# A change to a kernel

A Trainium2 kernel in raw Bass. Each change is traced through the code before it is run; then its result is given, and at the end why.

## The inputs

From the reference program:

~~~python
D_MODEL = 1024
BATCH = 1
SEQ = 2048
DEPTH = 1
DEC_BATCH = 8
DEC_SEQ = 1
PAST_LEN = 16384
PAGE_SIZE = 128
ML_HEADS = 4
ML_DK = D_MODEL // 8
ML_DV = D_MODEL // 8
ML_WIDTH = ML_HEADS * ML_DV
ML_QK_WIDTH = ML_HEADS * ML_DK
ML_CHUNK = 128
CM_HEADS = 4
CM_HEAD_DIM = D_MODEL // 8
CM_WIDTH = CM_HEADS * CM_HEAD_DIM
CM_CHUNK = 128
MIX_WIDTH = ML_WIDTH + CM_WIDTH
IN_SIZES = (ML_QK_WIDTH, ML_QK_WIDTH, ML_WIDTH, ML_WIDTH, ML_HEADS, ML_HEADS, CM_WIDTH, CM_WIDTH)
N_IN = sum(IN_SIZES)
D_FF = -(-8 * D_MODEL // (3 * 256)) * 256
N_MOD = 6
EPS = 1e-6
kernel_name = "hybrid_mlstm_chunkmlp_decode_step"
_drawn_inputs = setup_inputs
def setup_inputs(seed: int = 0) -> dict:
    key = jax.random.key(seed)
    ks = jax.random.split(key, 24)
    f = jnp.float32
    nrm = lambda k_, s: jax.random.normal(k_, s, f)
    inp = {}
    inp['x_prompt'] = nrm(ks[0], (BATCH, SEQ, D_MODEL))
    inp['x_sample'] = nrm(ks[1], (DEC_BATCH, DEC_SEQ, D_MODEL))
    inp['c_prompt'] = nrm(ks[2], (BATCH, D_MODEL))
    inp['c_sample'] = nrm(ks[3], (DEC_BATCH, D_MODEL))
    inp['state_mlstm_C'] = 0.5 * nrm(ks[4], (DEPTH, DEC_BATCH, ML_HEADS, ML_DV, ML_DK))
    inp['state_mlstm_n'] = 0.5 * nrm(ks[5], (DEPTH, DEC_BATCH, ML_HEADS, ML_DK))
    inp['state_mlstm_m'] = nrm(ks[6], (DEPTH, DEC_BATCH, ML_HEADS))
    inp['w_ada'] = nrm(ks[7], (DEPTH, D_MODEL, N_MOD * D_MODEL)) * D_MODEL ** -0.5
    inp['b_ada'] = 0.02 * nrm(ks[8], (DEPTH, N_MOD * D_MODEL))
    inp['g_norm1'] = 1.0 + 0.05 * nrm(ks[9], (DEPTH, D_MODEL))
    inp['w_in'] = nrm(ks[10], (DEPTH, D_MODEL, N_IN)) * D_MODEL ** -0.5
    f_bias = jnp.broadcast_to(jnp.linspace(3.0, 6.0, ML_HEADS, dtype=f), (DEPTH, ML_HEADS))
    i_bias = 0.1 * nrm(ks[11], (DEPTH, ML_HEADS))
    inp['b_gate'] = jnp.concatenate([i_bias, f_bias + 0.05 * nrm(ks[12], (DEPTH, ML_HEADS))], axis=-1)
    inp['g_mlstm_head'] = 1.0 + 0.05 * nrm(ks[13], (DEPTH, ML_HEADS, ML_DV))
    inp['ln_v_g'] = 1.0 + 0.05 * nrm(ks[14], (DEPTH, CM_HEADS, CM_HEAD_DIM))
    inp['ln_v_b'] = 0.02 * nrm(ks[15], (DEPTH, CM_HEADS, CM_HEAD_DIM))
    inp['w_s'] = nrm(ks[16], (DEPTH, CM_HEADS, CM_CHUNK, CM_CHUNK)) * CM_CHUNK ** -0.5
    inp['b_s'] = 1.0 + 0.1 * nrm(ks[17], (DEPTH, CM_HEADS, CM_CHUNK))
    inp['w_out'] = nrm(ks[18], (DEPTH, MIX_WIDTH, D_MODEL)) * MIX_WIDTH ** -0.5
    inp['g_norm2'] = 1.0 + 0.05 * nrm(ks[19], (DEPTH, D_MODEL))
    inp['w_gate_up'] = nrm(ks[20], (DEPTH, D_MODEL, 2 * D_FF)) * D_MODEL ** -0.5
    inp['w_down'] = nrm(ks[21], (DEPTH, D_FF, D_MODEL)) * D_FF ** -0.5
    inp['g_final'] = 1.0 + 0.05 * nrm(ks[22], (D_MODEL,))
    return inp
def setup_inputs(seed=0):
    import zlib
    import numpy as np
    out = dict(_drawn_inputs(seed))
    spreads = {}
    factors = {'g_mlstm_head': 4.37, 'ln_v_b': 2.856}
    for name, (base, spread) in spreads.items():
        noise = np.random.default_rng([zlib.crc32(name.encode()), seed]).standard_normal(out[name].shape)
        drawn = base * np.exp(spread * noise) if base else spread * noise
        out[name] = __import__('jax').numpy.asarray(drawn.astype(out[name].dtype))
    for name, factor in factors.items():
        out[name] = (out[name] * factor).astype(out[name].dtype)
    return out
~~~

## The kernel

This version passes the check below. Parts that the changes do not touch are left out, as marked.

~~~python
from contextlib import ExitStack
import concourse.bass as bass
from concourse import mybir
F32 = mybir.dt.float32
F32R = mybir.dt.float32r
BF16 = mybir.dt.bfloat16
ALU = mybir.AluOpType
ACT = mybir.ActivationFunctionType
AX = mybir.AxisListType
P = 128
D = 1024
KT = D // P
SEQ = 2048
BLK = 512
NBLK = SEQ // BLK
TT = BLK // P
# ... lines 17 to 23 left out
DFF = 2816
FT = DFF // P
# ... lines 26 to 37 left out
S_DOWN = S_UP + 2 * FT
OUT_Q = KT // 2
DOWN_Q = FT // 2
N_DOWN = 2 * DOWN_Q
QM = FT // 2
HB = BLK // 2
PIECES = ((0, 4), (4, 8), (8, QM))
SEVEN_K = ((0, 2), (2, 4), (4, 6), (6, 8), (8, 9), (9, QM))
# ... lines 46 to 55 stand in the diff
       20, "CMS", "CU0", 21, "CU1", "ML", 22, "CU2", 23, "CU3"]
SAMPLES = {2: ("SG", "SV"), 3: ("SW",), 4: ("SD",), 6: ("SC",), 7: ("C0", "C1"), 8: ("C2", "C3"),
# ... lines 58 to 61 left out
N_ADA = NMOD * D // BLK
# ... lines 63 to 65 left out
N_TH_IN = 7
# ... lines 67 to 70 left out
    def __init__(self, sem, per=0, before=0):
        self.sem, self.per, self.before = sem, per, before
    def at(self, blk, n):
        return blk * self.per + (self.before + n)
def hybrid_step(nc, x_prompt, x_sample, c_prompt, c_sample, state_C, state_n, state_m, w_ada, b_ada,
# ... lines 76 to 79 left out
    with ctx:
        base = 16896
        def place(name, shape, dt, at):
            return nc.alloc_sbuf_tensor_at(name, shape, dt, offset=base + at)
# ... lines 84 to 95 left out
        xn = place("xn", [P, KT, TT, P], F32, HL)
# ... lines 97 to 99 left out
        x_sb, X = new("x_sb", [P, TT, D], F32)
        x1, X1 = new("x1", [P, TT, D], F32)
        work, WK = new("work", [P, 4, BLK], F32)
# ... lines 103 to 105 left out
        raw2, _ = new("raw2", [P, KT, P], F32)
        kb = 1024
# ... lines 108 to 122 left out
        quad = place("quad", [P, QM, 4, HB], F32, U)
        part = place("part", [P, QM, 4, HB], F32R, U + 44 * kb)
# ... lines 125 to 136 stand in the diff
        k_tm = place("k_tm", [P, H, P], F32, X1 + 6 * kb + 128)
        col = place("col", [P, TT, P], F32, X1 + 8 * kb + 128)
        RT = place("RT", [P, BLK], F32, X1 + 10 * kb + 128)
        R1 = place("R1", [P, BLK], F32, X1 + 12 * kb + 128)
        CN, _ = new("CN", [P, H, PN], F32)
# ... lines 142 to 151 left out
        ident, _ = new("ident", [P, P], F32)
# ... lines 153 to 169 left out
        WD, _ = new("WD", [P, TT, H], F32)
        dd, _ = new("dd", [P, 4, H], F32)
        SS, _ = new("SS", [P, TT, H], F32)
# ... lines 173 to 175 left out
        MV, _ = new("MV", [P, TT, H, 2], F32)
# ... lines 177 to 229 left out
        for n, w in (("g", 8), ("pg", 8), ("bg", 8), ("nA", 4), ("e", 4), ("l", 4), ("lf", 4), ("mi", 4), ("m", 4),
                     ("m0", 4), ("em", 4), ("qk", 4), ("nq", 4), ("den", 4), ("den2", 4), ("quant", 16),
# ... lines 232 to 236 left out
        assert base + top[0] <= 229344, top[0]
        gt1 = place("gt1", [P, D], F32, U)
# ... lines 239 to 245 stand in the diff
        T = bank[2:4]
        SP_, EP_, N1, N2 = bank[4:8]
        def two_banks(first, step):
            return banks[:, first:first + step + 1:step, 0:2 * PN].rearrange("p b (h e) -> p b h e", e=PN)
        PV, QC, KV = two_banks(4, 2), two_banks(5, 2), two_banks(2, 1)
        s_gu = N1[:, 0:FT * 2 * NB].rearrange("p (i u b) -> p i u b", u=2, b=NB)
# ... lines 252 to 254 left out
        NT_BANK = [SP_, EP_, N1, N2]
        FIRST_NORM_BANK = [EP_, G[0], SP_, N1, N2, T[0], G[1], T[1]]
        UP_NORM_BANK = [G[0], SP_, EP_, N1, N2, T[0], T[1], G[1]]
        OUT_BANK = [G[0], T[0], T[1], G[1]]
        DOWN_BANK = [T[0], T[1], G[0], G[1]]
        SEVEN_BANK = {P1: T, P2: T, P5: G, P6: (N1, N2), P7: T, P3: G, P4: T}
        sems = {}
        def sem(name):
            if name not in sems:
                sems[name] = ctx.enter_context(nc.semaphore(name))
            return sems[name]
# ... lines 266 to 285 left out
        def signal(name, per, before=0):
            return Signal(sem(name), per, before)
        raw_in = [signal(f"raw_in{i}", 16 * (S_DOWN // 2 + 1)) for i in range(2)]
        sev_in = [signal(f"sev_in{i}", 16 * (NSEV // 3 - (i < 2))) for i in range(3)]
# ... lines 290 to 296 stand in the diff
        lo_done = signal("lo_done", NSLAB)
        slab_used = signal("slab_used", NSLAB, 1)
        evac = signal("evac", N_WIN + FT, 1)
        silu_done = signal("silu_done", FT, 1)
        gated = signal("gated", FT, 1)
        act_hi_done = signal("act_hi_done", FT)
        act_ready = signal("act_ready", FT)
        tile_ps = signal("tile_ps", 2 * (TT - 1))
# ... lines 305 to 311 stand in the diff
        ms = signal("ms", TT + 2, 1)
# ... lines 313 to 318 left out
        h32 = signal("h32", 2 * KT, KT)
        h_ready = signal("h_ready", 2 * KT, KT + 2)
# ... lines 321 to 364 left out
        def sev_product(n):
            prod, w = divmod(n, len(SEVEN_K))
            return prod, SEVEN_K[w], w == 0, w == len(SEVEN_K) - 1
        def sev_end(prod):
            return S_DOWN + len(SEVEN_K) * (prod + 1)
# ... lines 370 to 382 stand in the diff
        ada_v = w_ada[0].rearrange("(k p) n -> p k n", p=P)
# ... lines 384 to 388 left out
        down_v = w_down[0].rearrange("(k p) n -> p k n", p=P)
# ... lines 390 to 409 left out
        def _(sp):
            sp.dma_start(xs[0:NB, :], c_sample).then_inc(sem("c_in"), 16)
            sp.dma_start(xs[NB:R, :], c_prompt).then_inc(sem("cp_in"), 16)
            sp.dma_start(mod0[:, :], b_ada[:, 0:N_ADA0 * BLK].broadcast_to([R, N_ADA0 * BLK]))\
# ... lines 414 to 416 left out
            def load(blk, s, src, nk):
                if blk is not None:
                    sp.wait_ge(lo_done.sem, lo_done.at(blk, s - 1))
                sp.dma_start(raw[:, s % 2, 0:nk, :], src).then_inc(raw_in[s % 2].sem, 16)
# ... lines 421 to 427 stand in the diff
                if n < 2:
                    sp.wait_ge(lo_done.sem, lo_done.at(blk, S_DOWN + n - 1))
                    done = raw_in[n]
                else:
# ... lines 432 to 442 stand in the diff
                sp.dma_start(pairs(raw, s % 2), view[:, 2 * q:2 * q + 2, j * BLK:(j + 1) * BLK])\
                    .then_inc(raw_in[s % 2].sem, 16)
            def gate_row(done, dst, n, c0, c1):
                sp.dma_start(dst, gate_rows[n:n + 1, c0:c1].broadcast_to([P, c1 - c0])).then_inc(done.sem, 16)
            load_in(None, 0)
            load_in(None, 1)
            def sample_loads(s):
                if s == 3:
                    sp.wait_ge(sem("proj_out"), 16 * N_TH_IN)
                    for dst, src in ((proj[:, 0:GATE0], proj_rows[:, 0:GATE0]), (proj[:, GATE0:], proj_rows[:, U0:]),
                                     (sm["pg"][:, :], proj_rows[:, GATE0:U0])):
                        sp.dma_start(dst, src).then_inc(sem("proj_in"), 16)
                    for dst, src, single in ((sm["bg"][:, :], b_gate.broadcast_to([NB, 2 * H]), False),
# ... lines 456 to 459 left out
                        sp.dma_start(dst, src, allow_slow_non_contiguous=single).then_inc(sem("state_in"), 16)
                if s == 6:
                    sp.wait_ge(*once("vo_ps"))
                    for i, src in enumerate((ln_g, ln_b)):
                        sp.dma_start(lnrow[:, i, :], src.rearrange("o h e -> o (h e)").broadcast_to([NB, HW]))                            .then_inc(sem("srow_in"), 16)
# ... lines 465 to 473 left out
            def window_loads(blk, last=False):
                for s in range(2, N_WIN):
# ... lines 476 to 481 left out
                    if s == MAX_ROWS_AT + 1:
                        sp.wait_ge(max_out.sem, max_out.at(blk, 16))
                        for c in range(TT):
                            sp.dma_start(decay[:, c], max_rows[:, c * P:(c + 1) * P].unsqueeze(0)
                                         .broadcast_to([P, H, P])).then_inc(decay_in.sem, 16)
            def sp_block(blk):
                window_loads(blk)
                for n in range(N_OUT):
                    j, q = divmod(n, OUT_Q)
                    load_pair(blk, S_OUT + n, out_v, q, j)
                    if n == 0:
# ... lines 493 to 513 stand in the diff
                    sp.dma_start(raw[:, s, :, :], in_v[:, :, c:c + P]).then_inc(raw_in[s].sem, 16)
            def sp_last(blk):
# ... lines 516 to 524 left out
                for n in range(N_OUT):
                    j, q = divmod(n, OUT_Q)
                    load_pair(S_OUT + n, out_v, q, j)
                    if n == 0:
                        sp.wait_ge(sem("gates_out"), 64)
                        sp.wait_ge(b_done.sem, b_done.at(blk, TT))
                        gate_row(gt1_in, gt1[:, :], 0, 0, D)
                        sp.wait_ge(out_read.sem, out_read.at(blk, 0))
# ... lines 533 to 538 left out
                for n in range(N_DOWN):
                    j, q = divmod(n, DOWN_Q)
                    load_pair(S_DOWN + n, down_v, q, j)
                    if n == DOWN_Q + 4:
                        sp.wait_ge(out_read.sem, out_read.at(blk, 3 * TT))
# ... lines 544 to 548 left out
            for i in range(TT):
                sp.wait_ge(sem("y_row"), i + 1)
                sp.wait_ge(y_left.sem, y_left.at(NBLK - 1, i + 1))
                sp.dma_start(y_last[:, i, :], x1[:, i, :]).then_inc(sem("y_rows_out"), 16)
            sp.wait_ge(sem("y_rows_out"), 16 * TT)
        @block.gpsimd
        def _(pool):
            pool.memset(half[:, :], -0.5).then_inc(sem("z_ident"), 1)
            pool.memset(ident[:, :], 0.0).then_inc(sem("z_ident"), 1)
# ... lines 558 to 567 left out
            def power(done, out, src, width, rows):
                pool.tensor_tensor(out, src, half[0:rows, 0:width], ALU.pow).then_inc(done, 1)
# ... lines 570 to 572 left out
            def root(blk, n):
                pool.wait_ge(ms.sem, ms.at(blk, MEANS[n]))
                power(rs.sem, rrt[:, :], msq[:, :], TT, P)
            def tile_root(blk, i):
                pool.wait_ge(ms.sem, ms.at(blk, i + 1))
                t = i % TT
                power(rs.sem, rrt[:, t:t + 1], msq[:, t:t + 1], 1, P)
            pool.sem_inc(x1_free.sem, 1)
# ... lines 581 to 587 left out
            for m, ts in ((0, (4, 5)), (1, (10, 11))):
                for t in ts:
                    pool.wait_ge(thin_ev.sem, thin_ev.at(0, t + 1))
                    pool.dma_start(gate_rows[m:m + 1, t % 2 * BLK:(t % 2 + 1) * BLK], mod_rows(t)[NB:R, :])\
                        .then_inc(sem("gates_out"), 16)
# ... lines 593 to 610 left out
            def samples_mixing():
# ... lines 612 to 624 left out
                pool.tensor_tensor(by_head(lnrow[:, 0, :]), by_head(q8), each_head(sm["bs0"][:, :]), ALU.add).then_inc(done, 1)
# ... lines 626 to 676 stand in the diff
                    samples_state()
# ... lines 678 to 708 left out
                    state_out()
# ... lines 710 to 724 stand in the diff
                        pool.tensor_tensor(x1[:, i, 0:BLK], x1[:, i, 0:BLK], g_fin[:, 0:BLK], ALU.mult)\
# ... lines 726 to 731 left out
                else:
# ... lines 733 to 737 left out
                    pool.sem_inc(x1_free.sem, 1)
# ... lines 739 to 754 left out
        def _(act):
            def fetch(name, dst, src, single=False):
                act.dma_start(dst, src, allow_slow_non_contiguous=single).then_inc(sem(name), 16)
# ... lines 758 to 768 left out
            def squares(blk, n, x_tiles, c0=0, c1=D, part=0, rows=range(TT)):
                if n >= 0:
                    act.wait_ge(ms.sem, ms.at(blk, MEANS[n - 1]))
                before = {-1: -TT, 0: 0, 1: 2 * TT, 2: 3 * TT}[n] + part * TT
                for i in rows:
                    if n >= 0 or i > 0:
                        act.wait_ge(squared.sem, squared.at(blk, before + i))
                    act.activation((up_junk if n == 0 else junk)[:, c0:c1], x_tiles[:, i, c0:c1], ACT.Square,
                                   accum_out=ssum[:, part, i:i + 1]).then_inc(squared.sem, 1)
# ... lines 778 to 781 left out
            def load_ada(t):
                act.wait_ge(thin_used.sem, max(t - 1, N_ADA0))
                act.dma_start(thin_stage(t), ada_v[:, :, t * BLK:(t + 1) * BLK]).then_inc(thin_in[t % 4].sem, 16)
                if t >= N_ADA0 + 4:
                    act.wait_ge(sem("modT_ps"), t - 6)
                    act.wait_ge(sem("gates_out"), 32)
# ... lines 788 to 842 left out
            def split_hi_seven(blk, n):
                (m0, m1), (src, dst, _) = sev_product(n)[1], sev_slot(n)
# ... lines 845 to 851 stand in the diff
                act.wait_ge(raw_in[s].sem, raw_in[s].at(blk, 16 * (S_DOWN // 2 + 2)))
                act.wait_ge(slab_used.sem, slab_used.at(blk, NSLAB - 2 + s))
                act.activation(w_hi[:, s], raw[:, s], ACT.Copy).then_inc(hi_done.sem, 1)
            def first_product_out(blk):
                act.wait_ge(gated.sem, gated.at(blk, FT))
                for i in range(2):
                    if i == 0:
                        act.wait_ge(prod_ps.sem, prod_ps.at(blk, 1))
                    else:
                        act.wait_ge(slab_used.sem, slab_used.at(blk, sev_end(P1)))
                    act.activation(work[:, 2 + i], SEVEN_BANK[P1][i], ACT.Copy).then_inc(u_set.sem, 1)
# ... lines 863 to 869 stand in the diff
            def scale_right(blk, rows):
                act.wait_ge(rs.sem, rs.at(blk, MEANS[1]))
                for i in rows:
                    act.activation(xn[:, KT // 2:KT, i, :],
                                   x_sb[:, i, BLK:D].rearrange("p (k e) -> p k e", e=P), ACT.Copy,
                                   scale=rrt[:, i:i + 1]).then_inc(right_scaled.sem, 1)
# ... lines 876 to 882 stand in the diff
            def mix_slab(blk, s):
# ... lines 884 to 921 left out
            def act_block(blk, last, first=False):
                for step in PRE + MIX:
                    if isinstance(step, int):
                        if first and step == N_WIN // 2:
                            act.wait_ge(sem("gates_out"), 64)
# ... lines 927 to 1014 left out
                for n in range(0 if last else NSEV):
# ... lines 1016 to 1021 left out
                    prod, w = divmod(n, len(SEVEN_K))
# ... lines 1023 to 1077 left out
        def _(ve):
# ... lines 1079 to 1081 left out
            def link(ins):
                at["n"] += 1
                ins.then_inc(chain.sem, 1)
                if at["blk"] is None:
                    ve.wait_ge(chain.sem, at["n"])
                else:
                    ve.wait_ge(chain.sem, chain.at(at["blk"], at["n"]))
# ... lines 1089 to 1155 left out
            def thin_in_rows(t):
# ... lines 1157 to 1160 left out
                row = thin_rows(t)[:, 0:n]
# ... lines 1162 to 1171 left out
            def middle_columns():
                ve.wait_ge(sem("modT_ps"), 7)
                ps = turned(SP_, 2, 5)
# ... lines 1175 to 1405 left out
            def vs_center(blk):
                v = vs_tm[:, :, :, :].rearrange("p c h e -> p (c h) e")
                mean = MV[:, :, :, 0].rearrange("p c h -> p (c h)")
                ve.tensor_tensor(v, v, each_head(mean), ALU.subtract).then_inc(lnv_done.sem, 1)
# ... lines 1410 to 1439 left out
            def out_tiles(blk, j):
# ... lines 1441 to 1444 left out
                for i in range(TT):
                    tile_ready(blk, 0, j, i, S_OUT + (j + 1) * OUT_Q)
                    link(ve.tensor_tensor(x1[:, i, cols], OUT_BANK[i][:, :], gt1[:, cols], ALU.mult))
                    ve.sem_inc(out_read.sem, 1)
                    ve.tensor_tensor(x1[:, i, cols], x1[:, i, cols], x_sb[:, i, cols], ALU.add)\
                        .then_inc(zadd.sem, 1)
# ... lines 1451 to 1454 left out
            def down_tiles(blk, j, ending=False):
                cols = slice(j * BLK, (j + 1) * BLK)
                ve.wait_ge(gt2_in.sem, gt2_in.at(blk, 16 * (j + 1)))
                if ending:
                    ve.wait_ge(sem("s_read"), N_OUT + 2 * FT + N_DOWN)
                    ve.tensor_copy(s_ev[:, :], SP_[:, :]).then_inc(sem("s_evict"), 1)
                    left_mean(blk, 3 * TT)
                for i in range(TT):
                    tile_ready(blk, 1, j, i, S_DOWN + (j + 1) * DOWN_Q)
                    ve.wait_ge(zadd.sem, zadd.at(blk, (2 + j) * TT + i))
                    link(ve.tensor_tensor(work[:, 0], DOWN_BANK[i][:, :], work[:, 1], ALU.mult))
                    ve.sem_inc(out_read.sem, 1)
                    ve.tensor_tensor(x1[:, i, cols], x1[:, i, cols], work[:, 0], ALU.add)\
                        .then_inc(zadd.sem, 1)
# ... lines 1469 to 1476 left out
            def split_lo_seven(blk, n):
                (m0, m1), (src, hi, lo) = sev_product(n)[1], sev_slot(n)
                ve.wait_ge(hi_done.sem, hi_done.at(blk, S_DOWN + n + 1))
                src, hi, lo = (sev_flat(t, m1 - m0) for t in (src, hi, lo))
                ve.tensor_tensor(lo, src, hi.bitcast(F32), ALU.subtract).then_inc(lo_done.sem, 1)
            def product_ready(blk, prod, i):
                if i == 0:
# ... lines 1484 to 1504 stand in the diff
                    ve.wait_ge(u_set.sem, u_set.at(blk, i + 1))
                    ve.tensor_tensor(work[:, 2 + i], work[:, 2 + i], SEVEN_BANK[P6][i], ALU.add).then_inc(sev_read.sem, 1)
                for i in range(2):
# ... lines 1508 to 1519 stand in the diff
                    rows_11(blk)
                elif n == sev_end(P6) - S_DOWN:
# ... lines 1522 to 1533 stand in the diff
                    ve.scalar_tensor_tensor(out=x1[:, i, BLK:D], in0=x1[:, i, BLK:D], scalar=rrt[:, i:i + 1],
                                            in1=g_fin[:, BLK:D], op0=ALU.mult, op1=ALU.mult).then_inc(sem("y_row"), 1)
# ... lines 1536 to 1557 left out
            def sample_residual(ps, turned, gate, src, out):
                ve.wait_ge(sem("s_turn"), turned)
                ps = ps[:, 0:KT * NB].rearrange("p (k b) -> p k b", b=NB)
# ... lines 1561 to 1563 left out
            def sample_mean(n):
                ve.wait_ge(sem("s_sum_ps"), n)
                ps = EP_[:, KT * NB:] if n == 1 else N2
# ... lines 1567 to 1588 left out
            def ve_block(blk, last, first=False):
# ... lines 1590 to 1660 left out
                def gate_tile(i, m=None, kappa=0):
                    split_lo(blk, S_UP + 1, j=i * 2)
# ... lines 1663 to 1668 stand in the diff
                        out = quad[:, bass.ds(m, 1), kappa::2, :].rearrange("p o t e -> p (o t) e")
                        ve.tensor_tensor(out, both(work[:, 2]), both(G[1][:, :]), ALU.mult).then_inc(gated.sem, 1)
                        ve.wait_ge(act_hi_done.sem, act_hi_done.at(blk, 1) + i)
# ... lines 1672 to 1677 stand in the diff
                    ve.tensor_tensor(act_lo[:, bass.ds(i, 1), :], work[:, 3:4, :],
                                     act_hi[:, bass.ds(i, 1), :].bitcast(F32), ALU.subtract)\
                        .then_inc(act_ready.sem, 1)
                if first:
                    for i in range(2 * N_TH_IN):
                        gate_tile(i, i // 2, i % 2)
                        if i % 2 == 1 and i > 1:
                            thin_in_rows(TH_IN + i // 2 - 1)
                    thin_in_rows(TH_IN + N_TH_IN - 1)
                if last:
# ... lines 1688 to 1696 stand in the diff
                    ve.tensor_copy(C_end[:, :, :], heads(EP_))
# ... lines 1698 to 1708 left out
                for n in range(NSEV + 1):
                    seven_out(blk, n)
                    if n + 2 < NSEV:
# ... lines 1712 to 1717 stand in the diff
                            .then_inc(ms.sem, 1)
                    if n == LEFT_AT:
                        scale_left(blk)
                    norm_tiles(blk, 1, NORM_AFTER.get(n - 1, ()))
# ... lines 1722 to 1724 left out
            ve_block(0, False, first=True)
            with ve.Fori(1, NBLK - 1) as blk:
# ... lines 1727 to 1729 left out
            ve.tensor_copy(s_y[0:NB, BLK:D], NT_BANK[1][0:NB, :]).then_inc(sem("s_done"), 1)
        @block.tensor
        def _(pe):
# ... lines 1733 to 1748 left out
            pe.sem_inc(thin_ev.sem, 2)
            pe.sem_inc(h_ready.sem, 2)
# ... lines 1751 to 1753 left out
            pe.transpose(T[0][:, 0:NPR], prm[:, :], ident[0:NPR, 0:NPR]).then_inc(sem("small_ps"), 1)
            def spatial_constants(step):
                if step == 0:
                    pe.wait_ge(sem("ws_masked"), 1)
                    pe.wait_ge(h32.sem, h32.at(0, 0))
# ... lines 1759 to 1885 left out
            def tile_product(out, slot, x_hi, x_lo, k0, i, start, stop, before_k=None):
                lo, hi = pairs(w_lo, slot), pairs(w_hi, slot)
# ... lines 1888 to 1895 left out
            def seven_products(blk):
                for n in range(NSEV):
                    prod, (m0, m1), begins, ends = sev_product(n)
                    _, hi, lo = sev_slot(n)
                    pe.wait_ge(lo_done.sem, lo_done.at(blk, S_DOWN + n + 1))
                    for i in range(2):
                        if begins and prod == P2:
                            pe.wait_ge(u_set.sem, u_set.at(blk, i + 1))
                        if begins and prod in (P7, P3, P4):
                            pe.wait_ge(sev_read.sem, sev_read.at(blk, {P7: 0, P3: 4, P4: 6}[prod] + i + 1))
                        for m in range(m0, m1):
                            if i == 0 and prod <= P2:
                                pe.wait_ge(act_ready.sem, act_ready.at(blk, 2 * m + prod + 1))
                            if i == 0 and prod > P2 and m % 4 == 0:
                                pe.wait_ge(part_lo.sem, part_lo.at(blk, 3 * (prod - P5) + m // 4 + 1))
                            x_hi, x_lo = (part[:, m, 2 * (prod % 2) + j, i * P:(i + 1) * P] for j in range(2))
                            w = slice((m - m0) * BLK, (m - m0 + 1) * BLK)
                            high, low = (sev_flat(t, 2)[:, w] for t in (hi, lo))
                            out = SEVEN_BANK[prod][i]
                            start = begins and m == m0 and prod in (P1, P5, P6, P7)
                            stop = ends and m == m1 - 1
# ... lines 1917 to 1919 left out
                        if ends and i == 0:
# ... lines 1921 to 1928 stand in the diff
                mm(out[:, 0:KT * NB], onerow[:, :], s_sq[:, :, :].rearrange("p k b -> p (k b)"), start=True,
# ... lines 1930 to 1934 left out
            def up_norm(blk, last):
                def turn(i, ks):
                    for k in ks:
                        if i == 0 and k in (0, 5, 6, 7):
                            pe.wait_ge(out_read.sem, out_read.at(blk, TT + {0: 1, 5: 2, 6: 3, 7: 4}[k]))
# ... lines 1940 to 1946 left out
                for k in range(KT // 2, KT):
                    if last and UP_NORM_BANK[k] is N2:
                        pe.wait_ge(sem("s_evict"), 1)
                    for i in range(TT):
# ... lines 1951 to 1963 stand in the diff
                for k in range(KT):
                    w = slice(H * k, H * k + P)
                    if k == 0:
                        pe.wait_ge(h32.sem, h32.at(0, FIRST_NORM_BANK.index(G[0]) + 1 - KT))
# ... lines 1968 to 1974 left out
            def gates(blk):
                pe.wait_ge(h32.sem, h32.at(blk, 0))
# ... lines 1977 to 2232 left out
~~~

## The check

Each version is built for the chip and then run in the instruction-level simulator with its race detector on. The run must end, and the outputs must be finite and agree with the reference within bounds. A version can fail by a data race, a semaphore race, a deadlock, NaN or inf, wrong values, a read of memory that it has not written, or a refusal by the build. The simulator fills memory that was never written with NaN and refuses most reads of bytes that still belong to an earlier tile. The race detector takes semaphore waits and drains, with what follows from them, as order. Queue order serves between TensorE's matmuls and transposes, except in the row-tile case below; on another engine it does not order a compute instruction's write after an earlier compute instruction's read, whatever the distance. It also counts as data races, when nothing orders them, two engines on one PSUM bank and 32-partition quadrant, reads included; two matmuls from different row tiles of one tiling mode into one bank and quadrant; and two Pool instructions in which different Q7 cores both read or both write the same 16 partitions, the cores being counted from each operand's start partition. A wait on an engine's compute instruction covers its earlier compute instructions. Most reads of SBUF or PSUM bytes last written under another tensor's name are refused, padding included.

## Change 1, to the kernel above

~~~diff
--- before.py
+++ after.py
@@ -46,10 +46,10 @@
 NSEV = 7 * len(SEVEN_K)
 NSLAB = S_DOWN + NSEV
 P1, P2, P5, P6, P7, P3, P4 = range(7)
-NORM_AFTER = {31: (0, 1), 33: (2, 3), 37: (4, 5), 39: (6, 7)}
-SQUARES_AT = (20, 21, 22, 23)
-MEAN_AT, LEFT_AT, RIGHT_AT = 25, 28, (28, 29)
-G1_AT = 18
+NORM_AFTER = {22: (0, 1), 27: (2, 3), 33: (4, 5), 38: (6, 7)}
+SQUARES_AT = (13, 14, 15, 16)
+MEAN_AT, LEFT_AT, RIGHT_AT = 18, 20, (20, 21)
+SUMS_AT = {1: 0, 2: 1, 3: 2, 4: 3, 5: 4, 6: 5, 7: 6, 8: 7, 9: 8, 10: 9, 11: 10, 12: 11}
 MAX_ROWS_AT = 9
 PRE = [0, 1, 2, 3, "R1", 4, "V0", "R2", 5, "V1", "R3", 6, "V2", 7, "R4", "V3", 8, 9, "COL", 10, "WD", 11]
 MIX = ["A0", 12, "B0", 13, "A1", 14, "B1", 15, "A2", "GV", 16, "B2", 17, "VST", 18, "A3", 19, "SO", "B3",
@@ -125,12 +125,11 @@
         s_quad = place("s_quad", [P, QM, HB], F32, X)
         w2_hi, w2_lo = (place("w2_" + n, [P, KT, P], F32R, HT + at * kb) for n, at in (("hi", 8), ("lo", 12)))
         w3_hi, w3_lo = (place("w3_" + n, [P, KT, P], F32R, U + at * kb) for n, at in (("hi", 0), ("lo", 4)))
-        wd_in = place("wd_in", [P, 2, D], F32, X)
-        wd_sums = place("wd_sums", [P, 4, BLK], F32, X + 8 * kb)
+        wd_tmp = place("wd_tmp", [P, 7, BLK], F32, X)
+        gate_full = raw2[:, :, :].rearrange("p k n -> p (k n)")
         both = lambda ap: ap.rearrange("p (a b) -> p a b", b=HB)
         t_sum = [quad[:, 2 + 2 * i:4 + 2 * i, 0, :] for i in range(2)]
-        gate_right = quad[:, 6:8, 0, :]
-        next_tmp = [quad[:, 8:10, i, :] for i in range(2)]
+        next_tmp = [quad[:, 8:10, 2 * i, :] for i in range(2)]
         E_sb = place("E_sb", [P, H, P], F32, X1)
         P_sb = place("P_sb", [P, H, P], F32, X1 + 2 * kb)
         vg = place("vg", [P, H, PN], F32, X1 + 4 * kb)
@@ -239,7 +238,7 @@
         gate_rows = nc.dram_tensor("gate_rows", [2, D], F32).ap()
         max_rows = nc.dram_tensor("max_rows", [H, BLK], F32).ap()
         proj_rows = nc.dram_tensor("proj_rows", [NB, N_IN], F32).ap()
-        wd_scratch = nc.dram_tensor("wd_scratch", [4, P, QM, BLK], F32).ap()
+        wd_scratch = nc.dram_tensor("wd_scratch", [7, P, QM, BLK], F32).ap()
         banks = ctx.enter_context(nc.psum_tensor("banks", [P, 8, 512], F32))
         bank = [banks[:, i, :] for i in range(8)]
         G = bank[0:2]
@@ -290,7 +289,9 @@
         prod_ps = signal("prod_ps", 7)
         u_set = signal("u_set", 2)
         sev_read = signal("sev_read", 12)
-        quad_sum = signal("quad_sum", 12)
+        quad_sum = signal("quad_sum", 4 * QM)
+        wd_scaled = signal("wd_scaled", 0)
+        wd_summed = signal("wd_summed", 0)
         part_hi = signal("part_hi", 15)
         part_lo = signal("part_lo", 15)
         hi_done = signal("hi_done", NSLAB)
@@ -305,7 +306,7 @@
         out_read = signal("out_read", 2 * TT, 1)
         zadd = signal("zadd", 4 * TT)
         gt1_in = signal("gt1_in", 16)
-        gt2_in = signal("gt2_in", 32)
+        gt2_in = signal("gt2_in", 0)
         x_in = signal("x_in", 16)
         x_next = signal("x_next", 1)
         squared = signal("squared", 4 * TT, TT)
@@ -370,13 +371,13 @@
         def sev_slot(n):
             if n % 3 < 2:
                 return raw[:, n % 3], w_hi[:, n % 3], w_lo[:, n % 3]
-            return (raw2, w2_hi, w2_lo) if n < 36 else (raw2, w3_hi, w3_lo)
+            return (raw2, w2_hi, w2_lo) if n < 33 else (raw2, w3_hi, w3_lo)
         def sev_flat(t, nk):
             return t.rearrange("p k n -> p (k n)")[:, 0:nk * BLK]
         def sev_landed(n):
             return sev_in[n % 3], 16 * (n // 3 + (n % 3 == 2))
         def piece_source(prod, m0, m1):
-            return {P5: s_quad[:, m0:m1, :], P6: s_quad[:, m0:m1, :], P7: quad[:, m0:m1, 2, :],
+            return {P5: s_quad[:, m0:m1, :], P6: quad[:, m0:m1, 0, :], P7: quad[:, m0:m1, 2, :],
                     P3: quad[:, m0:m1, 1, :], P4: quad[:, m0:m1, 3, :]}[prod]
         def each_head(ap, n=P):
             return ap.unsqueeze(2).broadcast_to([ap.shape[0], ap.shape[1], n])
@@ -421,7 +422,6 @@
             def load_in(blk, s):
                 c = IN_COLS[s]
                 load(blk, s, in_v[:, :, c:c + P], KT)
-            even_odd = w_down[0].rearrange("(m t p) n -> p t m n", t=2, p=P)
             def load_seven(blk, n):
                 prod, (m0, m1), _, _ = sev_product(n)
                 dst = sev_slot(n)[0]
@@ -432,11 +432,7 @@
                     if n > 2:
                         sp.wait_ge(lo_done.sem, lo_done.at(blk, S_DOWN + n - 2))
                     done = sev_in[n % 3]
-                if prod in (P1, P2, P3):
-                    kappa, c = {P1: (0, 0), P2: (1, 0), P3: (1, BLK)}[prod]
-                    src = even_odd[:, kappa, m0:m1, c:c + BLK]
-                else:
-                    src = wd_scratch[{P5: 0, P6: 1, P7: 2, P4: 3}[prod], :, m0:m1, :]
+                src = wd_scratch[(0, 2, 1, 5, 4, 3, 6)[prod], :, m0:m1, :]
                 sp.dma_start(sev_flat(dst, m1 - m0).rearrange("p (k n) -> p k n", n=BLK), src).then_inc(done.sem, 16)
             def load_pair(blk, s, view, q, j):
                 sp.wait_ge(lo_done.sem, lo_done.at(blk, s - 1))
@@ -493,21 +489,15 @@
                         sp.wait_ge(sem("gates_out"), 64)
                         sp.wait_ge(b_done.sem, b_done.at(blk, TT))
                         gate_row(gt1_in, gt1[:, :], 0, 0, D)
-                        sp.wait_ge(out_read.sem, out_read.at(blk, 0))
-                        gate_row(gt2_in, work[:, 1], 1, 0, BLK)
                 with sp.Fori(0, FT) as i:
                     for u in range(2):
                         sp.wait_ge(lo_done.sem, lo_done.at(blk, S_UP + u - 1) + i * 2)
                         sp.dma_start(raw[:, u, :, :], up_v[:, :, bass.ds(i * P + u * DFF, P)])\
                             .then_inc(raw_in[u].sem, 16)
                 for n in range(NSEV):
-                    if n == len(SEVEN_K) * P5:
-                        sp.wait_ge(sem("wd_out"), 16 * QM)
+                    if n < len(SEVEN_K):
+                        sp.wait_ge(sem("wd_out"), 16 * SEVEN_K[n][1])
                     load_seven(blk, n)
-                    if n == G1_AT:
-                        sp.wait_ge(quad_sum.sem, quad_sum.at(blk, 9))
-                        sp.dma_start(gate_right, gate_rows[1:2, BLK:D].rearrange("o (a b) -> o a b", b=HB)
-                                     .broadcast_to([P, 2, HB])).then_inc(gt2_in.sem, 16)
                 for s in range(2):
                     sp.wait_ge(lo_done.sem, lo_done.at(blk, NSLAB - 2 + s))
                     c = IN_COLS[s]
@@ -626,51 +616,17 @@
                 pool.wait_ge(done, 5)
                 pool.tensor_tensor(q8, lnrow[:, 0, :], u8, ALU.mult).then_inc(done, 1)
             def down_sums():
+                pool.wait_ge(sem("gates_out"), 64)
+                pool.dma_start(gate_full, gate_rows[1:2, :].broadcast_to([P, D])).then_inc(sem("wd_gate"), 16)
                 pool.wait_ge(zadd.sem, zadd.at(0, 2 * TT))
                 pairs_v = w_down[0].rearrange("(m t p) n -> m p t n", t=2, p=P)
-                done = sem("wd_sum")
                 for m in range(QM):
-                    if m > 0:
-                        pool.wait_ge(done, 4 * m)
-                    pool.dma_start(wd_in[:, :, :], pairs_v[m]).then_inc(sem("wd_in"), 16)
-                    pool.wait_ge(sem("wd_in"), 16 * (m + 1))
-                    if m > 0:
-                        pool.wait_ge(sem("wd_out"), 16 * m)
-                    b11, b12, b21, b22 = (wd_in[:, i, j * BLK:(j + 1) * BLK] for i in range(2) for j in range(2))
-                    pool.tensor_tensor(wd_sums[:, 0], b12, b11, ALU.subtract).then_inc(done, 1)
-                    pool.tensor_tensor(wd_sums[:, 2], b22, b12, ALU.subtract).then_inc(done, 1)
-                    pool.wait_ge(done, 4 * m + 1)
-                    pool.tensor_tensor(wd_sums[:, 1], b22, wd_sums[:, 0], ALU.subtract).then_inc(done, 1)
-                    pool.wait_ge(done, 4 * m + 3)
-                    pool.tensor_tensor(wd_sums[:, 3], b21, wd_sums[:, 1], ALU.subtract).then_inc(done, 1)
-                    pool.wait_ge(done, 4 * m + 4)
-                    pool.dma_start(wd_scratch[:, :, m, :].rearrange("q p n -> p q n"), wd_sums[:, :, :])\
+                    pool.dma_start(wd_tmp[:, 0:4, :].rearrange("p (t j) n -> p t (j n)", t=2), pairs_v[m])\
+                        .then_inc(sem("wd_in"), 16)
+                    pool.wait_ge(wd_summed.sem, m + 1)
+                    pool.dma_start(wd_scratch[:, :, m, :].rearrange("q p n -> p q n"), wd_tmp[:, :, :])\
                         .then_inc(sem("wd_out"), 16)
-                pool.wait_ge(sem("wd_out"), 16 * QM)
-            def quad_sums(blk):
-                def total(first, out, a, b, op):
-                    for i, (m0, m1) in enumerate(PIECES):
-                        pool.tensor_tensor(out(m0, m1), a(m0, m1), b(m0, m1), op).then_inc(quad_sum.sem, 1)
-                    pool.wait_ge(quad_sum.sem, quad_sum.at(blk, first + 3))
-                s = lambda m0, m1: s_quad[:, m0:m1, :]
-                a11, a12, a21, a22 = (lambda m0, m1, q=q: quad[:, m0:m1, q, :] for q in range(4))
-                def low_parts(prod):
-                    for i, (m0, m1) in enumerate(PIECES):
-                        n = 3 * (prod - P5) + i + 1
-                        pool.wait_ge(part_hi.sem, part_hi.at(blk, n))
-                        hi, lo = (part[:, m0:m1, 2 * (prod % 2) + j, :] for j in range(2))
-                        pool.tensor_tensor(lo, piece_source(prod, m0, m1), hi.bitcast(F32), ALU.subtract)\
-                            .then_inc(part_lo.sem, 1)
-                    pool.wait_ge(part_lo.sem, part_lo.at(blk, 3 * (prod - P5) + 3))
-                pool.wait_ge(gated.sem, gated.at(blk, FT))
-                pool.wait_ge(act_ready.sem, act_ready.at(blk, FT))
-                total(0, s, a21, a22, ALU.add)
-                total(3, a21, a11, a21, ALU.subtract)
-                low_parts(P5)
-                total(6, s, s, a11, ALU.subtract)
-                low_parts(P6)
-                total(9, a12, a12, s, ALU.subtract)
-                return low_parts
+                    pool.wait_ge(sem("wd_out"), 16 * (m + 1))
             def pool_block(blk, last, first=False):
                 if last:
                     samples_mixing()
@@ -710,15 +666,13 @@
                 if not last:
                     if first:
                         down_sums()
-                    low_parts = quad_sums(blk)
+                    pool.wait_ge(part_lo.sem, part_lo.at(blk, 3))
+                    pool.wait_ge(quad_sum.sem, quad_sum.at(blk, 9 if first else 4 * QM))
                     pool.dma_start(x_sb[:, :, :], x_v[bass.ds(blk + 1, 1)].rearrange("o p i d -> p (o i) d"))\
                         .then_inc(x_in.sem, 16)
                     pool.wait_ge(x_in.sem, x_in.at(blk, 32))
                     pool.sem_inc(x_next.sem, 1)
-                    low_parts(P7)
-                    low_parts(P3)
                     root(blk, 1)
-                    low_parts(P4)
                 if last:
                     pool.wait_ge(squared.sem, squared.at(blk, 3 * TT))
                     for i in range(TT):
@@ -845,7 +799,7 @@
                 done, count = sev_landed(n)
                 act.wait_ge(done.sem, done.at(blk, count))
                 act.wait_ge(slab_used.sem, slab_used.at(blk, S_DOWN + max(n - 2, 0)))
-                if n == 38:
+                if n == 35:
                     act.wait_ge(part_lo.sem, part_lo.at(blk, 13))
                 act.activation(sev_flat(dst, m1 - m0), sev_flat(src, m1 - m0), ACT.Copy).then_inc(hi_done.sem, 1)
             def split_hi_next(blk, s):
@@ -863,7 +817,8 @@
             def high_part(blk, prod, i):
                 m0, m1 = PIECES[i]
                 if prod != P4:
-                    act.wait_ge(quad_sum.sem, quad_sum.at(blk, {P5: 0, P7: 3, P6: 6, P3: 9}[prod] + i + 1))
+                    first = {P5: 0, P7: 3, P6: 6, P3: 9}[prod] + i + 1
+                    act.wait_ge(quad_sum.sem, quad_sum.at(blk, first if isinstance(blk, int) else 4 * QM))
                 act.wait_ge(slab_used.sem, slab_used.at(blk, sev_end(prod - 2)))
                 act.activation(part[:, m0:m1, 2 * (prod % 2), :], piece_source(prod, m0, m1), ACT.Copy)\
                     .then_inc(part_hi.sem, 1)
@@ -876,7 +831,7 @@
             def norm_tile(blk, n, k, a_col, b_col):
                 act.wait_ge(trx.sem, trx.at(blk, n * KT + k + 1))
                 act.wait_ge(h_ready.sem, h_ready.at(blk, n * KT + k - 1))
-                ps = UP_NORM_BANK[k] if n == 0 else NT_BANK[k % 4] if n == 1 else FIRST_NORM_BANK[k]
+                ps = UP_NORM_BANK[k] if n == 0 else NT_BANK[k % 2] if n == 1 else FIRST_NORM_BANK[k]
                 out = next_tmp[k % 2] if n == 1 else work[:, 2 + k % 2]
                 act.activation(out, both(ps[:, :]) if n == 1 else ps[:, :], ACT.Identity,
                                scale=a_col[:, k:k + 1], bias=b_col[:, k:k + 1]).then_inc(h32.sem, 1)
@@ -1484,21 +1439,13 @@
                     ve.wait_ge(prod_ps.sem, prod_ps.at(blk, prod + 1))
                 else:
                     ve.wait_ge(slab_used.sem, slab_used.at(blk, sev_end(prod)))
-            def gained(blk, i, row, j, gate, src):
-                link(ve.tensor_tensor(both(work[:, 0]), src, gate, ALU.mult))
-                out = x1[:, row, j * BLK:(j + 1) * BLK]
-                ve.tensor_tensor(out, out, work[:, 0], ALU.add).then_inc(zadd.sem, 1)
-                ve.wait_ge(zadd.sem, zadd.at(blk, i))
-            gate_left = both(work[:, 1])
             def rows_11(blk):
-                ve.wait_ge(gt2_in.sem, gt2_in.at(blk, 16))
                 for i in range(2):
                     product_ready(blk, P2, i)
-                    link(ve.tensor_tensor(both(work[:, 0]), both(SEVEN_BANK[P2][i]), gate_left, ALU.mult))
+                    out = x1[:, i, 0:BLK]
+                    ve.tensor_tensor(out, out, SEVEN_BANK[P2][i], ALU.add).then_inc(zadd.sem, 1)
+                    ve.wait_ge(zadd.sem, zadd.at(blk, 2 * TT + i + 1))
                     ve.sem_inc(sev_read.sem, 1)
-                    out = x1[:, i, 0:BLK]
-                    ve.tensor_tensor(out, out, work[:, 0], ALU.add).then_inc(zadd.sem, 1)
-                    ve.wait_ge(zadd.sem, zadd.at(blk, 2 * TT + i + 1))
             def sums_u(blk):
                 for i in range(2):
                     product_ready(blk, P6, i)
@@ -1508,12 +1455,48 @@
                     ve.wait_ge(sev_read.sem, sev_read.at(blk, 3 + i))
                     ve.tensor_tensor(t_sum[i], both(work[:, 2 + i]), both(SEVEN_BANK[P5][i]), ALU.add)\
                         .then_inc(sev_read.sem, 1)
-            def rows_with(blk, prod, j, gate, parts, row0, count):
+            def rows_with(blk, prod, j, parts, row0, count):
                 for i in range(2):
                     product_ready(blk, prod, i)
                     link(ve.tensor_tensor(both(work[:, 0]), parts[i], both(SEVEN_BANK[prod][i]), ALU.add))
                     ve.sem_inc(sev_read.sem, 1)
-                    gained(blk, 2 * TT + count + i + 1, row0 + i, j, gate, both(work[:, 0]))
+                    out = x1[:, row0 + i, j * BLK:(j + 1) * BLK]
+                    ve.tensor_tensor(out, out, work[:, 0], ALU.add).then_inc(zadd.sem, 1)
+                    ve.wait_ge(zadd.sem, zadd.at(blk, 2 * TT + count + i + 1))
+            def low_part(blk, prod, i):
+                m0, m1 = PIECES[i]
+                hi, lo = (part[:, m0:m1, 2 * (prod % 2) + j, :] for j in range(2))
+                ve.wait_ge(part_hi.sem, part_hi.at(blk, 3 * (prod - P5) + i + 1))
+                ve.tensor_tensor(lo, piece_source(prod, m0, m1), hi.bitcast(F32), ALU.subtract)\
+                    .then_inc(part_lo.sem, 1)
+            def quad_total(which, ms):
+                a11, a12, a21, a22 = (quad[:, ms, q, :] for q in range(4))
+                s1 = s_quad[:, ms, :]
+                out, a, b, op = ((s1, a21, a22, ALU.add), (a21, a11, a21, ALU.subtract), (a11, s1, a11, ALU.subtract),
+                                 (a12, a12, a11, ALU.subtract))[which]
+                ve.tensor_tensor(out, a, b, op).then_inc(quad_sum.sem, 1)
+            def quad_piece(n):
+                which, i = divmod(n, 3)
+                if which >= 2:
+                    ve.wait_ge(quad_sum.sem, {2: 0, 3: 6}[which] + i + 1)
+                quad_total(which, slice(*PIECES[i]))
+            def quad_tile(blk, m):
+                for which in range(4):
+                    if which >= 2:
+                        ve.wait_ge(quad_sum.sem, quad_sum.at(blk, {2: 1, 3: 3}[which]) + m * 4)
+                    quad_total(which, bass.ds(m, 1))
+            def down_scale(m, t):
+                if t == 0:
+                    ve.wait_ge(sem("wd_gate"), 16)
+                    ve.wait_ge(sem("wd_in"), 16 * (m + 1))
+                row = wd_tmp[:, 2 * t:2 * t + 2, :].rearrange("p j n -> p (j n)")
+                ve.tensor_tensor(row, row, gate_full, ALU.mult).then_inc(wd_scaled.sem, 1)
+            def down_sum(m, j):
+                ve.wait_ge(wd_scaled.sem, 5 * m + (2, 2, 4, 5)[j])
+                b = [wd_tmp[:, i] for i in range(7)]
+                out, in0, in1 = ((b[4], b[3], b[1]), (b[1], b[1], b[0]), (b[5], b[3], b[1]), (b[6], b[2], b[5]))[j]
+                done = wd_summed if j == 3 else wd_scaled
+                ve.tensor_tensor(out, in0, in1, ALU.subtract).then_inc(done.sem, 1)
             def seven_out(blk, n):
                 u_sum = [both(work[:, 2 + i]) for i in range(2)]
                 if n == sev_end(P2) - S_DOWN:
@@ -1522,12 +1505,11 @@
                     sums_u(blk)
                 elif n == sev_end(P7) - S_DOWN:
                     ve.wait_ge(sev_read.sem, sev_read.at(blk, 6))
-                    ve.wait_ge(gt2_in.sem, gt2_in.at(blk, 32))
-                    rows_with(blk, P7, 1, gate_right, t_sum, 2, 2)
+                    rows_with(blk, P7, 1, t_sum, 2, 2)
                 elif n == sev_end(P3) - S_DOWN:
-                    rows_with(blk, P3, 1, gate_right, u_sum, 0, 4)
+                    rows_with(blk, P3, 1, u_sum, 0, 4)
                 elif n == NSEV:
-                    rows_with(blk, P4, 0, gate_left, u_sum, 2, 6)
+                    rows_with(blk, P4, 0, u_sum, 2, 6)
             def final_rows(blk):
                 def right_half(i):
                     ve.wait_ge(rs.sem, rs.at(blk, TT + i + 1))
@@ -1663,6 +1645,9 @@
                     ve.wait_ge(evac.sem, evac.at(blk, N_WIN + 1) + i)
                     ve.tensor_tensor(work[:, 2], work[:, 2], G[0][:, :], ALU.mult).then_inc(silu_done.sem, 1)
                     split_lo(blk, S_UP + 2, j=i * 2)
+                    if first and kappa == 1:
+                        for j in range(4):
+                            down_sum(m, j)
                     ve.wait_ge(slab_used.sem, slab_used.at(blk, S_UP + 2) + i * 2)
                     ve.wait_ge(silu_done.sem, silu_done.at(blk, 1) + i)
                     if not last:
@@ -1672,6 +1657,11 @@
                         ve.tensor_tensor(part[:, bass.ds(m, 1), 2 * kappa + 1, :], quad[:, bass.ds(m, 1), kappa, :],
                                          part[:, bass.ds(m, 1), 2 * kappa, :].bitcast(F32), ALU.subtract)\
                             .then_inc(act_ready.sem, 1)
+                        if first and kappa == 0:
+                            for t in range(2):
+                                down_scale(m, t)
+                        if not first and kappa == 1:
+                            quad_tile(blk, m)
                         return
                     ve.tensor_tensor(work[:, 3], work[:, 2], G[1][:, :], ALU.mult).then_inc(gated.sem, 1)
                     ve.wait_ge(act_hi_done.sem, act_hi_done.at(blk, 1) + i)
@@ -1688,9 +1678,12 @@
                     with ve.Fori(0, FT) as i:
                         gate_tile(i)
                 else:
-                    with ve.Fori(N_TH_IN if first else 0, QM) as m:
-                        for kappa in range(2):
-                            gate_tile(m * 2 + kappa, m, kappa)
+                    for i in range(2 * N_TH_IN, FT if first else 0):
+                        gate_tile(i, i // 2, i % 2)
+                    if not first:
+                        with ve.Fori(0, QM) as m:
+                            for kappa in range(2):
+                                gate_tile(m * 2 + kappa, m, kappa)
                 ve.wait_ge(slab_used.sem, slab_used.at(blk, S_DOWN))
                 if last:
                     ve.wait_ge(sem("fin_ps"), 1)
@@ -1712,6 +1705,15 @@
                         split_lo_seven(blk, n + 2)
                     elif n != NSEV - 1:
                         split_lo(blk, NSLAB + (n == NSEV))
+                    if first and n in SUMS_AT:
+                        if SUMS_AT[n] == 0:
+                            ve.wait_ge(sem("wd_out"), 16 * QM)
+                        quad_piece(SUMS_AT[n])
+                        if SUMS_AT[n] == 11:
+                            ve.sem_inc(quad_sum.sem, 4 * QM - 12)
+                    prod, w = divmod(n, len(SEVEN_K))
+                    if P2 <= prod < P4 and w < len(PIECES):
+                        low_part(blk, prod + 1, w)
                     if n == MEAN_AT:
                         ve.wait_ge(squared.sem, squared.at(blk, 3 * TT))
                         ve.tensor_scalar(msq[:, :], ssum[:, 0, :], 1.0 / D, EPS, ALU.mult, ALU.add)\
@@ -1921,8 +1923,6 @@
                             ins.then_inc(prod_ps.sem, 1)
                     ins.then_inc(slab_used.sem, 1)
                     if n in NORM_AFTER:
-                        if n == min(NORM_AFTER):
-                            pe.wait_ge(sev_read.sem, sev_read.at(blk, 4))
                         norm_out(blk, NORM_AFTER[n])
             def sample_sum(out):
                 pe.wait_ge(sem("s_sq"), sums_done[0] + 1)
@@ -1951,13 +1951,13 @@
                         turn(i, (k,))
             def norm_out(blk, ks):
                 for k in ks:
-                    if k >= 4:
-                        pe.wait_ge(h32.sem, h32.at(blk, KT + k - 3))
+                    if k >= 2:
+                        pe.wait_ge(h32.sem, h32.at(blk, KT + k - 1))
                     for i in range(TT):
                         if k % 4 == 0:
                             half_scaled = left_scaled if k == 0 else right_scaled
                             pe.wait_ge(half_scaled.sem, half_scaled.at(blk, i + 1))
-                        ins = pe.transpose(NT_BANK[k % 4][:, i * P:(i + 1) * P], xn[:, k, i, :], ident[:, :])
+                        ins = pe.transpose(NT_BANK[k % 2][:, i * P:(i + 1) * P], xn[:, k, i, :], ident[:, :])
                     ins.then_inc(trx.sem, 1)
             def first_products():
                 slab_ready(0, 0)
~~~

### Trace

1. The hunks in order.
 - Constants: NORM_AFTER becomes 22/27/33/38, SQUARES_AT, MEAN_AT, LEFT_AT and RIGHT_AT move earlier, and SUMS_AT replaces G1_AT.
 - Buffers: `wd_tmp` [P,7,BLK] at X, `gate_full` as a view of raw2, `next_tmp` in quad slots 0 and 2.
 - `wd_scratch` grows to 7 planes.
 - Signals: quad_sum has 44 per block, wd_scaled and wd_summed are new, gt2_in has per 0.
 - `sev_slot` switches at 33. P6's source becomes quad slot 0.
 - SP: every seven-product load comes from wd_scratch, and the gate-row loads on gt2_in go from sp_block.
 - Pool: down_sums keeps only DMAs, and quad_sums goes.
 - ScalarE: waits in split_hi_seven and high_part; NT_BANK[k % 2].
 - VectorE: ungated rows, plus low_part, quad_total, quad_piece, quad_tile, down_scale and down_sum.
 - TensorE: norm_out uses two banks, and the sev_read wait goes.

2. Sizes. wd_tmp is 7*512*4 = 14336 bytes, inside x_sb's 16384. gate_full is 8*128 = 1024 floats, equal to D. No SBUF is added.

3. Do the planes match the products? The load gives slot 2t+j: b11, b12, b21, b22 in 0..3. down_sum gives b4 = b22-b12, b1 = b12-b11, b5 = b22-b1, b6 = b21-b5. The map (0,2,1,5,4,3,6) over P1,P2,P5,P6,P7,P3,P4 picks b11, b21, b12-b11, b5, b22-b12, b22, b6. These are the removed Pool formulas and the removed even_odd slices, now scaled by the gate. The values agree.

4. Can SP overwrite gate_full (raw2) while it is being read? Load n=2 writes raw2 after wd_out 96 only, which covers m=0..5. Load n=1 before it waits lo_done S_DOWN, whose last increment is the first split_lo of tile 21. down_scale(10, 0..1) stands at the end of tile 20, earlier on the same engine, so that wait covers it. This closes.

5. Do the scratch reads wait enough? n=0 waits wd_out 32 for m 0:2, n=1 waits 64 for 2:4, n=2 waits 96, n=3 waits 128, n=4 waits 144, n=5 waits 176. Pool waits for each output before the next input. Tile 21 needs load 0 for slab S_DOWN; that load needs only wd_out 32, so there is no cycle. m=10 is summed in tile 21 after that split, and load 5 follows. No cycle is visible.

6. wd_scaled counts. Per m there are two scales and sums j=0,1,2, making five; j=3 increments wd_summed. Before sums of m=0 the value is 2; after j=0 it is 3, after j=1 it is 4, after j=2 it is 5. The waits are 2, 2, 4, 5. For m=10 they are 52, 52, 54, 55. Writes are complete before the values are read: j=2 reads the new b1 after 4, and j=3 reads b5 after 5.

7. The same waits must also cover overwrites. j=0 is `(b[4], b[3], b[1])`: it reads b[1]. j=1 is `(b[1], b[1], b[0])`: it writes b[1]. Is anything between them? j=1 waits `5 * m + 2`, for m=0 the value 2, already reached by the two scales. j=0's own increment produces 3, and nothing waits for 3 before j=1. The calls are `for j in range(4): down_sum(m, j)`, with no link and no other instruction between. Both are VectorE instructions over SBUF bytes X+2048..X+4095. The check says that queue order on such an engine does not order a write after an earlier read. The read by j=0 and the write by j=1 are therefore unordered. It happens for every m from 0 to 10.

8. Does quad_tile show the same shape? which=0 reads a21 into s1; which=1 writes a21 with no wait at all (the wait is under `if which >= 2`). which=2 writes a11 after quad_sum 4m+1, which covers only which=0, while which=1 reads a11. which=3 waits 4m+3 and is covered. So blocks 1 and 2 carry two more such pairs per m. The removed Pool code waited quad_sum first+3 after each total, and those waits left with it.

9. The first block's quad_piece calls are spread over n=1..12. The first waits wd_out 176 before s_quad overlays wd_tmp, so that overlay is ordered. The last adds 44-12 = 32, giving 44 in all.

10. Early x_sb load: Pool waits part_lo 3, covering the P5 reads of s_quad, and quad_sum 9 or 44, covering which=2, the last sum that reads s_quad. This closes.

11. next_tmp[1] lies in quad slot 2, rows 8:10, which P7's third piece reads. That low part is issued at n=20 before scale_left at n=20, and the transposes wait left_scaled. The VectorE wait covers it, and ScalarE's own high part precedes through part_hi. The slot 0 rows belong to P6, whose low parts come at n=12..14. This closes too.

12. NT_BANK[k % 2] uses SP_ and EP_ only. From k=2 the wait is h32 KT+k-1, the eviction of tile k-2. P6 holds N1 and N2, so dropping the sev_read 4 wait frees nothing in use.

13. gt2_in with per 0: only the last block loads it now, with counts 16 and 32, and down_tiles waits for those. Lines 533 to 548 are partly hidden and do not decide anything.

14. Weighing. Arithmetic, counts and the overlays hold. The pair in step 7 comes first, in block 0 at tile 1, on every schedule; step 8 repeats it in later blocks. The values would probably still come out right, but the detector should report a VectorE write to wd_tmp[:, 1] unordered with the preceding VectorE read. The forecast is a data race.

Verdict before the run: it fails with a data race (chance of passing: 13 in 100).

### Result

The version passed the check. It also gave the right result on a Trainium2 chip.

## Why change 1 passed

A near version failed with a data race:

~~~text
RaceCondition: Single-core race (core 0)
READ(quad_76) without proper synchronization with prior op WRITE(quad_76) which is Activation instruction #303, but this READ is only synchronized with Activation instructions through #301.
Prior Instruction I-2029 : ACT Activation wait:S[h_ready]>=18 out=[dt.float32@quad_76_set+8448:[[11264, 128], [1024, 2], [1, 256]]] in=[dt.float32@banks_set+2560:[[4096, 128], [1, 512]], dt.float32@modT_104_set+1:[[48, 128], [1, 1]], dt.float32@A1_106_set+1:[[8, 128], [1, 1]], 0] func=ActivationFunctionType.Identity  update:S[h32]++1
[cut]
~~~

From that version to this one:

~~~diff
--- before.py
+++ after.py
@@ -130,5 +130,5 @@
         both = lambda ap: ap.rearrange("p (a b) -> p a b", b=HB)
         t_sum = [quad[:, 2 + 2 * i:4 + 2 * i, 0, :] for i in range(2)]
-        next_tmp = [quad[:, 8:10, i, :] for i in range(2)]
+        next_tmp = [quad[:, 8:10, 2 * i, :] for i in range(2)]
         E_sb = place("E_sb", [P, H, P], F32, X1)
         P_sb = place("P_sb", [P, H, P], F32, X1 + 2 * kb)
~~~

The tightest place is where the next block's norm tiles borrow rows 8:10 of `quad` while the products still read it. NORM_AFTER now starts at 22. P7's third low part is issued at n=20, before `scale_left` in the same pass, and the first transposes wait on left_scaled. P6's low parts end at n=14. So slots 0 and 2 are free, which `quad[:, 8:10, 2 * i, :]` uses.

The near version had `quad[:, 8:10, i, :]`. Its message shows the write at element 8448 = 8*1024 + 256, which is row 8, slot 1. The wait `S[h_ready]>=18` fits k=1. Slot 1 is P3's source `quad[:, m0:m1, 1, :]`. The read is likely ScalarE's own `high_part` of P3's third piece, issued at n=26, after tile k=1 follows slab 22. It was synchronized only through Activation #301, and the write is #303.

The unwaited VectorE pairs also passed. In each, the later instruction reads in place the bytes it overwrites: `(b[1], b[1], b[0])`, `(a21, a11, a21, ...)`, `(a11, s1, a11, ...)`. Likely this in-place read is why none of them was reported. The Trainium skill calls the VectorE queue strict FIFO. No message names these pairs.

The trace in hindsight. Step 7 found a pair that the run did not report: "The read by j=0 and the write by j=1 are therefore unordered." It applied the stated rule on a write after an earlier read and did not weigh that j=1, `(b[1], b[1], b[0])`, also reads b[1]. Step 8 repeated this for a21 and a11, which are in place as well. The printed tuples show that every overwrite left without a wait on the previous reader is in place. That this is what the detector accepts is inferred from the pass, which conflicts with the bare wording of the check. Step 14 then carried the supposed race into the forecast, placing it on every schedule.

Step 11 was right and found the real risk: slot 2 is last read as P7's source at n=20, before the first norm tile. It did not contrast slot 1, which P3 needs until n=26. The counts in steps 4 to 6 recount correctly.

To carry over. When a change moves work earlier and lends it rows of a live buffer, list for each borrowed slot its last reader's loop index against the first new write. Before forecasting a data race for a VectorE write after an earlier VectorE read, check whether the overwriting instruction also reads exactly those bytes in place: such pairs were not reported here, but only a wait or an explicit drain, or what follows from them, orders them.
